# A change to a kernel

A Trainium2 kernel in raw Bass. Each change is traced through the code before it is run; then its result is given, and at the end why.

## The inputs

From the reference program:

~~~python
D_MODEL = 1024
BATCH = 1
SEQ = 256
DEPTH = 1
MEM_LEN = 256
POOL_WINDOWS = (2, 4, 8, 16)
POOL_GROUPS = 4
POOL_GROUP_DIM = D_MODEL // 8
POOL_DIM = POOL_GROUPS * POOL_GROUP_DIM
MLA_HEADS = 8
QK_NOPE_DIM = 128
QK_ROPE_DIM = 64
V_HEAD_DIM = 128
Q_LORA_RANK = 384
KV_LORA_RANK = 256
MLA_V_DIM = MLA_HEADS * V_HEAD_DIM
ROPE_THETA = 10000.0
Q_BLOCK = 128
XATTN_HEADS = 4
XATTN_HEAD_DIM = 128
XATTN_DIM = XATTN_HEADS * XATTN_HEAD_DIM
N_BRANCHES = 3
IN_SPLIT_SIZES = (POOL_DIM, Q_LORA_RANK, KV_LORA_RANK, QK_ROPE_DIM, XATTN_DIM, N_BRANCHES * D_MODEL)
D_IN = sum(IN_SPLIT_SIZES)
N_GROUPS = 4
EXPERTS_PER_GROUP = 8
N_EXPERTS = N_GROUPS * EXPERTS_PER_GROUP
TOP_K = 2
D_EXPERT = D_MODEL // 4
MOE_BLOCK = 128
RMS_EPS = 1e-6
NEG_INF = -1e30
N_HEADS = 16
HEAD_DIM = D_MODEL // N_HEADS
N_MIXERS = 2
CHUNK = 64
LEFT_CHUNKS = 8
BAND = (LEFT_CHUNKS + 1) * CHUNK
REL_CLIP = 128
N_REL = (CHUNK - 1) + REL_CLIP + 1
N_A_LAYERS = (DEPTH + N_MIXERS - 1) // N_MIXERS
def setup_inputs(seed=0):
    out = dict(first_inputs(seed))
    for name, value in second_inputs(seed + 1).items():
        if name != "x":
            out[name + "_2"] = value
    return out
def setup_inputs(seed=0):
    import zlib
    import numpy as np
    out = dict(_drawn_inputs(seed))
    spreads = {}
    factors = {'gate_b': 3.337,
     'mem_norm_g': 2.777,
     'b_router_group': 8.0,
     'b_router_expert': 2.71,
     'g_post_mix_2': 3.501,
     'g_pre_ffn_2': 3.595,
     'g_post_ffn_2': 4.84}
    for name, (base, spread) in spreads.items():
        noise = np.random.default_rng([zlib.crc32(name.encode()), seed]).standard_normal(out[name].shape)
        drawn = base * np.exp(spread * noise) if base else spread * noise
        out[name] = __import__('jax').numpy.asarray(drawn.astype(out[name].dtype))
    for name, factor in factors.items():
        out[name] = (out[name] * factor).astype(out[name].dtype)
    return out
~~~

## The kernel

This version passes the check below. Parts that the changes do not touch are left out, as marked.

~~~python
from contextlib import ExitStack
import numpy as np
import concourse.bass as bass
from concourse import mybir
F = mybir.dt.float32
FR = mybir.dt.float32r
I32 = mybir.dt.int32
ALU = mybir.AluOpType
ACT = mybir.ActivationFunctionType
AX = mybir.AxisListType.X
P = 128
RAW = 7
# ... lines 13 to 15 left out
PIECES = 4
AHEAD = 3
FILL_X = 2
# ... lines 19 to 25 stand in the diff
MAGIC = 12582912.0
ABSENT = 3.0e38
TAKEN = 2.0e38
PI_IN = 3.1415925
TWO_PI_1 = 6.28125
# ... lines 31 to 37 stand in the diff
    c[:, C_ID:C_ID + P] = np.eye(P)
    c[:, C_TRI:C_TRI + P] = np.triu(np.ones((P, P)), 1)
    c[:, C_ONE] = 1.0
    causal = np.where(np.tril(np.ones((P, P))) > 0, 0.0, NEG)
    c[:, C_MASK:C_MASK + P] = causal
    c[:, C_MASK + 2 * P:C_MASK + 3 * P] = causal
    c[:, C_IOTA:C_IOTA + CAP] = np.arange(CAP)
# ... lines 45 to 54 left out
class Points:
# ... lines 56 to 60 left out
    def up(self, name, *key):
        if name not in self.sems:
            self.sems[name] = self.semaphore("p_" + name.replace(" ", "_"))
        n = self.count[name] = self.count.get(name, 0) + 1
        assert self.real or (name, key) not in self.value, (name, key)
        self.value[name, key] = n
        self.latest = (self.sems[name], n)
        return self.sems[name], 1
    def at(self, name, *key):
        return (self.sems[name], self.value[name, key]) if self.real else (None, 1)
    def own(self):
        return self.latest
class Counting:
# ... lines 74 to 76 left out
    wait_ge = then_inc = matmul = transpose = copy = activation = tensor_copy = tensor_tensor = nothing
# ... lines 78 to 81 left out
        self.unit, self.first, self.rows, self.k0, self.last = unit, first, rows, k0, last
class Weights:
    def __init__(self):
        self.units, self.pieces, self.run, self.raws, self.key, self.total = [], [], {}, {}, {}, {}
# ... lines 86 to 98 left out
    def whole(self, key, src):
        self.raws[key], self.key[len(self.units)] = len(self.units), key
        self.units.append((src, tuple(src.shape[1:]), False))
    def plan(self):
        freed = [u for u in range(self.dense_end) if self.units[u][2]]
        self.slot, self.before, self.nth = [0] * self.dense_end, [None] * self.dense_end, []
# ... lines 105 to 124 left out
        for z, (src, _, _) in zip(self.slot, self.units):
# ... lines 126 to 132 left out
    wt = Weights()
# ... lines 134 to 148 left out
    for key, w in (("uk", w_uk), ("uv", w_uv)):
# ... lines 150 to 164 left out
    wt.dense_end, wt.dense_pieces = len(wt.units), len(wt.pieces)
    for g in range(8):
        for key, w in (("eg", w_gate_e), ("eu", w_up_e), ("ed", w_down_e)):
            for n in range(4 * g, 4 * g + 4):
                wt.whole((key, n), w[0, n].rearrange("(p k) n -> p k n", p=P))
    wt.expert_end = len(wt.units)
# ... lines 171 to 182 left out
def whole(steps):
    for _ in steps:
        pass
def beside(main, fill, n):
    for _ in main:
        for _ in range(n):
            next(fill, None)
def build(nc, x, mem, positions, w_in, gate_b, w_uq, w_uk, w_uv, pool_w, w_mem_kv, w_br_pool, w_br_mla,
          w_br_mem, w_out, w_gate_e, w_up_e, w_down_e, w_qkv, w_o, w_gate, w_up, w_down,
          gvec, grow, w_route, b_route, rel_ext, cst, cst_pool, out, force_general=False):
# ... lines 193 to 197 left out
def program(nc, ctx, x, mem, positions, gate_b, gvec, grow, w_route, b_route, rel_ext, cst, out, wt,
            w_gate_e, w_up_e, w_down_e, force_general):
    def sb(name, shape, dt=F):
        return ctx.enter_context(nc.sbuf_tensor(name, shape, dt))
    def sem(name):
        return ctx.enter_context(nc.semaphore(name))
    points = Points(sem)
    up, at, own = points.up, points.at, points.own
    bank = [ctx.enter_context(nc.psum_tensor(f"ps{i}", [P, 512], F)) for i in range(8)]
    raw = sb("raw", [P, RAW, 2048])
    with ExitStack() as rounded:
        wh, wl, fra, frb = (rounded.enter_context(nc.sbuf_tensor(n, s, FR)) for n, s in (
            ("wh", [P, PIECES, 1024]), ("wl", [P, PIECES, 1024]), ("fra", [P, 8192]), ("frb", [P, 4096])))
    ext = sb("ext", [P, EXT, 2048])
    hT = [fra[:, a:a + 2048].rearrange("p (t n) -> p t n", t=8) for a in (0, 2048)]
# ... lines 213 to 218 left out
    X = sb("X", [P, 2, 1024])
    H = sb("H", [P, 2, 1024])
    junk = sb("junk", [P, 1024])
    C = sb("C", [P, C_END])
    G = sb("G", [P, G_END])
# ... lines 224 to 228 left out
    gb = sb("gb", [P, 2, 1024])
    rt = sb("rt", [P, 640])
    flag = sb("flag", [P, 1], I32)
    S = [S3[:, i, :] for i in range(3)]
    scr = S3[:, 0:2, :].rearrange("p a n -> p (a n)")
    PT = [junk[:, 0:512], junk[:, 512:1024]]
    ident = C[:, C_ID:C_ID + P]
    half = st[:, 88:90]
    posf = st[:, 92:94]
    cosb, sinb = cs[:, 0, :, :], cs[:, 1, :, :]
    def rms(name):
        k = st[:, RMS[name]:RMS[name] + 8]
        return k[:, 0:4], k[:, 4:8]
# ... lines 242 to 273 left out
    MO = ext[:, 8, :].rearrange("p (i n) -> p i n", i=2)
    AE = [S[0][:, 0:256], S[1][:, 0:256]]
    AT = [S[0][:, 256:512], S[1][:, 256:512]]
    bias = big[:, 0:4096].rearrange("p (h n) -> p h n", h=16)
    qT = big[:, 4096:6144].rearrange("p (t n) -> p t n", t=8)
    kT = big[:, 6144:8192].rearrange("p (t n) -> p t n", t=8)
# ... lines 280 to 288 left out
    tri, ones = C[:, C_TRI:C_TRI + P], C[:, C_ONE:C_ONE + 1].to_broadcast([P, P])
# ... lines 290 to 309 left out
    s_slot = [sem(f"s_slot{z}") for z in range(RAW + EXT + BIG)]
    def landed(u):
        return s_slot[wt.slot[u]], wt.nth[u]
    def released(u):
        if wt.units[u][2]:
            return at("wl", wt.final[u])
        key = wt.key[u]
        return at("taken", key[0], key[1] // 4) if key[0] in ("eg", "eu", "ed") else at("taken", key)
    s_load = {n: sem("s_" + n) for n in ("mem0", "mem1", "gvec", "cst", "x0", "x1", "pos", "gate0", "gate1", "gffn",
                                         "gfin", "wr", "br", "pm", "pf", "bias", "out")}
    def have(name, n=1):
        return s_load[name], 16 * n
    last = {key: run[-1] for key, run in wt.run.items()}
    LATE = wt.dense_pieces
    branches = [(br, c) for br in (0, 2, 1) for c in range(2)]
# ... lines 325 to 330 stand in the diff
        return at("taken", "poolc") if g == 3 else at("pooled", g)
    def mixed_at(h):
        return at("taken", "poolw") if h == 3 else at("mixed", h)
    def sync(e, real):
        def fetch(u):
            if wt.before[u] is not None:
                e.wait_ge(*released(wt.before[u]))
# ... lines 338 to 342 left out
            else:
                e.dma_start(dst, src).then_inc(s_slot[wt.slot[u]], 16)
        def load(name, dst, src):
            e.dma_start(dst, src).then_inc(s_load[name], 16)
        def gate_bias(n):
# ... lines 348 to 352 left out
            if n == 4:
                e.wait_ge(*at("values", "m", 7))
# ... lines 355 to 422 left out
    def tensor(e, real):
        tenant = {}
        def enter(b, *freed):
            if tenant.get(b):
                e.wait_ge(*at(*tenant[b]))
            tenant[b] = freed
        def warm(n, b, src=None):
            src = C if src is None else src
            enter(b)
            for _ in range(n):
                e.matmul(bank[b][:, 0:P], src[:, 0:P], src[:, 0:P], start=True, stop=True)
        def turn(name, src, nt, banks, ready, freed="lo", only=None):
            n = 0
            for a in range(0, nt, 4) if only is None else only:
                for i in range(2):
                    k = min(4, nt - a)
                    b = banks[n]
                    n += 1
                    enter(b, freed, name, a, i)
                    for point in ready[i]:
                        e.wait_ge(*point)
                    for j in range(k):
                        t = e.transpose(bank[b][:, P * j:P * j + P], src[:, i, P * (a + j):P * (a + j) + P], ident)
                    t.then_inc(*up("turn", name, a, i))
        def two_term(o, pairs, first, final, check=True):
# ... lines 448 to 450 left out
        def tokens(key, d, y, freed, ready=(), later=()):
# ... lines 452 to 472 left out
        def features(key, b0, y, freed, ready=(), later=()):
            yh, yl = y
            m = wt.units[wt.pieces[wt.run[key][0]].unit][1][1] // P
            for q in wt.run[key]:
                p = wt.pieces[q]
                h, l = halves(q)
                for point in ready if p.k0 == 0 else later if p.k0 == 4 else ():
                    e.wait_ge(*point)
                e.wait_ge(*at("wl", q))
                for kk in range(p.rows):
                    for j in range(m):
                        k, sl = p.k0 + kk, slice(P * j, P * j + P)
                        if k == 0 and j % 2 == 0:
                            enter(b0 + j // 2, *freed, j // 2)
                        t = two_term(bank[b0 + j // 2][:, 256 * (j % 2):256 * (j % 2) + 256],
                                     ((h[:, kk, sl], yh[:, k]), (h[:, kk, sl], yl[:, k]), (l[:, kk, sl], yh[:, k])),
                                     k == 0 and j % 2 == 0, k == wt.total[key] - 1, check=False)
                t.then_inc(*up("piece", q))
                yield
# ... lines 492 to 628 left out
        for _ in range(2):
# ... lines 630 to 633 left out
        for _ in range(2):
# ... lines 635 to 662 left out
        def count():
            enter(6, "counted")
            e.matmul(bank[6][:, 64:96], ones, M[:, 0, :], start=True, stop=False)
            e.matmul(bank[6][:, 64:96], ones, M[:, 1, :], start=False, stop=True).then_inc(*up("count"))
        def gather(g):
            z = g % 2
            e.wait_ge(*at("sel", g))
            if g == 0:
                e.wait_ge(*at("h2", 1))
                e.wait_ge(*at("h2 rest"))
# ... lines 673 to 679 left out
        def gather_weights(g):
# ... lines 681 to 684 left out
            t.then_inc(*up("CM turned", g))
# ... lines 686 to 698 left out
        def experts_down(g):
            z = g % 2
            enter(1, "AT", g)
            e.wait_ge(*at("expert a", g))
# ... lines 703 to 708 stand in the diff
            for c in range(2):
                enter(2 + c, ("YE act", "YE dve")[c], g)
                for k in range(2):
# ... lines 712 to 716 left out
        def combine(g):
            for c in range(2):
                e.wait_ge(*at(("YE act", "YE dve")[c], g))
                for i in range(2):
# ... lines 721 to 724 left out
                    if g == 7:
                        t.then_inc(*up("combined", i, c))
            if g < 7:
                t.then_inc(*up("combined", g))
# ... lines 729 to 737 left out
                gather(g + 1)
            experts_down(g)
            combine(g)
# ... lines 741 to 750 stand in the diff
            yield from qk(1, 1)
            yield from qk(3, 0)
            yield from vals(1, 1)
        def r_scores(h, b):
# ... lines 755 to 760 stand in the diff
                             kT[o:o + 64, h // 2, 0:P * (i + 1)], start=True, stop=True)
            t.then_inc(*up("scores", "r", h))
        def r_values(h):
            b = (h // 2) % 2
            if h % 2 == 0:
                enter(6 + b, "finished", "r", h + 1)
            o = 64 * (h % 2)
            e.wait_ge(*at("PT", "r", h))
            causal_values(bank[6 + b][o:o + 64, 0:256], H[:, 0, 64 * h:64 * h + 64],
                          H[:, 1, 64 * h:64 * h + 64], PT[h % 2]).then_inc(*up("values", "r", h))
        def wide(q, acc, freed, y, first, final, ready):
# ... lines 772 to 774 left out
            for i in range(2):
                for c in range(2):
# ... lines 777 to 780 left out
                    t = two_term(bank[2 * c + i][:, :], ((a, wh_), (b, wh_), (a, wl_)), first, final)
                    if final and (i, c) != (1, 1):
                        t.then_inc(*up("piece", q, i, c))
            t.then_inc(*up("piece", q))
        def o_tile(k):
# ... lines 786 to 791 stand in the diff
        for step, _ in enumerate(attention("r", 16, r_scores, causal, r_values)):
            if step < 8:
                for _ in range(FILL_B[step]):
                    next(fill, None)
# ... lines 796 to 813 left out
    def general_tensor(e):
        wg, wu = (v.rearrange("p (k n) -> p k n", k=8) for v in (wg_, wu_))
        wd = wd_.rearrange("p (k n) -> p k n", k=2)
        e.wait_ge(*at("MO", 1, 1))
# ... lines 818 to 840 left out
    def scalar(e, real):
        split, limit_q = [0], [LATE]
        def split_to(n):
            while split[0] <= min(n, limit_q[0] - 1):
                q = split[0]
                p = wt.pieces[q]
# ... lines 847 to 853 stand in the diff
                split[0] += 1
        def stream(key):
            for q in wt.run[key]:
                split_to(q + AHEAD)
                yield
        def square(acc, part, scratch, *point):
            e.activation(scratch[:, 0:part.shape[-1]], part, ACT.Square, accum_out=acc).then_inc(*up("squared", *point))
        def keep(dst, b, key, *point):
            e.wait_ge(*key)
            e.copy(dst, b).then_inc(*up("kept", *point))
        def two(b):
            return bank[b][:, :].rearrange("p (j n) -> p j n", j=2)
        def high(name, dst, nt, banks, gcol, only=None):
            n = 0
            for a in range(0, nt, 4) if only is None else only:
                for i in range(2):
                    k = min(4, nt - a)
                    v = bank[banks[n]][:, 0:k * P].rearrange("p (k n) -> p k n", k=k)
                    n += 1
                    o = dst[:, a:a + k, P * i:P * i + P]
                    e.wait_ge(*at("turn", name, a, i))
                    if gcol is None:
                        t = e.copy(o, v)
                    else:
                        for j in range(k):
                            t = e.activation(o[:, j, :], v[:, j, :], ACT.Copy, scale=G[:, gcol + a + j:gcol + a + j + 1])
                    t.then_inc(*up("hi", name, a, i))
        def attention(name, heads, width, exps, finish):
            for step in range(heads + 3):
                if 0 <= step - 2 < heads:
                    h = step - 2
                    e.wait_ge(*at("turned", name, h))
                    e.copy(PT[h % 2][:, 0:width], bank[5][:, 0:width]).then_inc(*up("PT", name, h))
# ... lines 887 to 898 left out
        def x_exps(h):
            e.wait_ge(*at("maximum", "x", h))
            for i in range(2):
                t = e.activation(S[h % 3][:, 256 * i:256 * i + 256], bank[4][:, 256 * i:256 * i + 256], ACT.Exp,
                                 bias=mx(h)[:, i:i + 1], scale=float(128 ** -0.5), accum_out=sums(h)[0][:, i:i + 1])
# ... lines 904 to 929 left out
        def latents():
# ... lines 931 to 947 left out
            for i in range(2):
                for j in range(2):
                    t = e.activation(ck[0][:, j, P * i:P * i + P], bank[6][:, 256 * i + P * j:256 * i + P * j + P], ACT.Copy,
                                     scale=G[:, G_KV + j:G_KV + j + 1])
# ... lines 952 to 974 left out
        def pooling():
# ... lines 976 to 978 left out
            for g in range(5):
                if g < 4:
                    keep(pT[:, g, :], bank[4 + g % 2][:, 0:256], pooled(g), "pT", g)
                if g:
# ... lines 983 to 985 left out
                    e.copy(yp[0][:, h, :], gts[0][h % 2][:, 0:256]).then_inc(*up("yp hi", h))
        def gate(n):
            yield from stream(("gate", *branches[n]))
            for i, g in enumerate(gts[n // 5]):
                e.wait_ge(*at("biased", n, i))
                e.activation(g, g, ACT.Tanh, scale=0.5).then_inc(*up("tanh", n, i))
# ... lines 992 to 1008 left out
        for _ in range(2):
# ... lines 1010 to 1013 left out
        for _ in range(2):
# ... lines 1015 to 1018 left out
        for c in range(2):
            for i in range(2):
                e.wait_ge(*at("x1", c, i))
                if (c, i) != (0, 0):
                    e.wait_ge(*own())
                square(rms("h2")[0][:, 2 * c + i:2 * c + i + 1], X[:, i, 512 * c:512 * c + 512], junk[:, 0:512], "h2", c, i)
# ... lines 1025 to 1031 stand in the diff
        e.wait_ge(*at("group maximum"))
        for i in range(2):
            t = e.activation(E4[:, i, :], gl[:, i, :], ACT.Exp, bias=ng[:, i, :], accum_out=gs[:, i, :])
        e.wait_ge(*at("expert maximum"))
        for i in range(2):
            t = e.activation(E32[:, i, :], EM[:, i, :], ACT.Exp, bias=nm[:, i, :])
        t.then_inc(*up("route exp"))
        def gather(g):
            e.wait_ge(*at("gathered", g, 0))
            e.copy(XE[g % 2][:, 0:4, :], bank[2][:, :].rearrange("p (j n) -> p j n", j=4)).then_inc(*up("XE act", g))
        gather(0)
        for g in range(8):
# ... lines 1044 to 1049 left out
            e.wait_ge(*at("CM turned", g))
            e.copy(CM[z], bank[1][:, 0:256]).then_inc(*up("CM", g))
            if g < 7:
                gather(g + 1)
            e.wait_ge(*at("AT turned", g))
            e.copy(AT[z], bank[1][:, 0:256]).then_inc(*up("AT", g))
            e.wait_ge(*at("down", g))
            e.copy(YE[0], bank[2][:, :]).then_inc(*up("YE act", g))
        if real:
# ... lines 1059 to 1081 stand in the diff
            yield from vals(1, 1)
        def r_finish(h):
            if h % 2:
# ... lines 1085 to 1091 stand in the diff
        for step, _ in enumerate(attention("r", 16, 384, causal_exps("r"), r_finish)):
            if step < 8:
                for _ in range(FILL_B[step]):
                    next(fill, None)
# ... lines 1096 to 1101 left out
        for i in range(2):
            for c in range(2):
                e.wait_ge(*(at("piece", q_o) if (i, c) == (1, 1) else at("piece", q_o, i, c)))
# ... lines 1105 to 1113 left out
        for c in range(12):
            z = c % 2
            if c < 11:
                whole(stream(("fg", c)))
                e.wait_ge(*at("piece", last["fg", c]))
                if c:
                    e.wait_ge(*at("al", c - 1))
                e.activation(S[0], bank[4 + 2 * z][:, :], ACT.Silu).then_inc(*up("silu", c, 0))
                whole(stream(("fu", c)))
                e.wait_ge(*at("a", c, 0))
                e.copy(ah[z].rearrange("p k n -> p (k n)"), S[1]).then_inc(*up("ah", c))
# ... lines 1125 to 1127 left out
        for i in range(2):
            for c in range(2):
                e.wait_ge(*(at("piece", q_f) if (i, c) == (1, 1) else at("piece", q_f, i, c)))
                e.wait_ge(*(at("squared", "ffn", 1) if (i, c) == (0, 0) else own()))
# ... lines 1132 to 1142 left out
    def vector(e, real):
        split, limit_q = [0], [LATE]
        def split_to(n):
            while split[0] <= min(n, limit_q[0] - 1):
                q = split[0]
                h, l = halves(q)
                e.wait_ge(*at("wh", q))
                e.tensor_tensor(l, piece_view(q), h.bitcast(F), ALU.subtract).then_inc(*up("wl", q))
                split[0] += 1
        def stream(key):
            for q in wt.run[key]:
                split_to(q + AHEAD)
                yield
        def square(acc, part, *point):
# ... lines 1157 to 1163 stand in the diff
            n = 0
            for a in range(0, nt, 4) if only is None else only:
                for i in range(2):
                    k = min(4, nt - a)
                    v = bank[banks[n]][:, 0:k * P].rearrange("p (k n) -> p k n", k=k)
                    n += 1
                    h, l = (d[:, a:a + k, P * i:P * i + P] for d in dst)
                    e.wait_ge(*at("hi", name, a, i))
                    if gcol is None:
                        t = e.tensor_tensor(l, v, h.bitcast(F), ALU.subtract)
                    else:
                        for j in range(k):
                            t = e.scalar_tensor_tensor(l[:, j, :], v[:, j, :], G[:, gcol + a + j:gcol + a + j + 1],
                                                       h[:, j, :].bitcast(F), ALU.mult, ALU.subtract)
                    t.then_inc(*up("lo", name, a, i))
# ... lines 1179 to 1218 left out
        e.wait_ge(*have("mem1"))
# ... lines 1220 to 1225 left out
        e.wait_ge(*have("x1"))
        e.wait_ge(*at("squared dve", "mem"))
        square(rms("x")[0][:, 1:2], X[:, 1, :], "x")
        e.wait_ge(*at("turn", "mem", 4, 1))
        for i in range(2):
            scaled("x", H, X, i)
        e.wait_ge(*have("pos"))
        e.wait_ge(*have("cst"))
# ... lines 1234 to 1238 left out
        for f, shift in ((0, 0.25), (1, 0.0)):
            o = cs[:, f, :, :]
            e.wait_ge(*own())
            e.tensor_scalar(fr[1], fr[0], float(1 / (2 * np.pi)), shift, ALU.mult, ALU.add).then_inc(*up("angle", f, "turns"))
            for c in (MAGIC, -MAGIC):
                e.wait_ge(*own())
                e.tensor_scalar(fr[1], fr[1], c, None, ALU.add).then_inc(*up("angle", f, c))
            for n, c in enumerate((TWO_PI_1, TWO_PI_2, TWO_PI_3)):
                e.wait_ge(*own())
                e.scalar_tensor_tensor(o, fr[1], -c, fr[0] if n == 0 else o, ALU.mult, ALU.add).then_inc(*up("angle", f, n))
            if f == 0:
                e.wait_ge(*own())
                e.tensor_scalar(o, o, float(np.pi / 2), None, ALU.add).then_inc(*up("angle", f, "cosine"))
            e.wait_ge(*own())
            e.tensor_scalar(o, o, PI_IN, -PI_IN, ALU.min, ALU.max).then_inc(*(up("angles") if f else up("angle", f, "in")))
        whole(stream(("mkv", 1)))
        low("x", hT, 8, (4, 5, 6, 7), G_MIX)
        whole(stream("xq"))
# ... lines 1257 to 1263 stand in the diff
            yield from stream("kvd")
# ... lines 1265 to 1271 stand in the diff
                e.tensor_scalar(lat2[:, i, :], src[:, 0:256], rms("kv")[1][:, i:i + 1], None, ALU.mult)
                x1, x2, ct, sn = src[:, 256:288], src[:, 288:320], cosb[:, i, :], sinb[:, i, :]
                e.tensor_tensor(tm[:, 0:32], x1, ct, ALU.mult)
# ... lines 1275 to 1283 left out
            e.wait_ge(*at("hi", "lat2", 0, 1))
            for i in range(2):
# ... lines 1286 to 1289 left out
                t.then_inc(*up("lo", "lat2", 0, i))
            e.memset(krT[0][64:128, :], 0.0)
            e.memset(krT[1][0:64, :], 0.0)
            e.wait_ge(*at("kr turned"))
# ... lines 1294 to 1297 left out
            for i in range(2):
# ... lines 1299 to 1304 left out
                e.wait_ge(*(at("piece", last["uqr"], 0) if i == 0 else at("piece", last["uqr"])))
# ... lines 1306 to 1373 left out
        for _ in range(2):
# ... lines 1375 to 1378 left out
        for _ in range(2):
# ... lines 1380 to 1383 left out
        def first_residual(c, i):
            xs = X[:, i, 512 * c:512 * c + 512]
            e.wait_ge(*(at("piece", last["out", c], 0) if i == 0 else at("piece", last["out", c])))
            e.tensor_tensor(xs, xs, bank[(2, 0)[c] + i][:, :], ALU.add).then_inc(*up("x1", c, i))
        def turned_residual(a, i):
            e.wait_ge(*at("turn", "x1", a, i))
            e.tensor_copy(x1T[:, a:a + 4, P * i:P * i + P],
                          bank[4 + a // 2 + i][:, :].rearrange("p (j n) -> p j n", j=4)).then_inc(*up("x1T", "x1", a, i))
        def gains(c, i):
            k8 = slice(64 * c, 64 * c + 64)
            e.tensor_tensor(H[:, i, :].rearrange("p (k c) -> p k c", k=8)[:, :, k8],
                            X[:, i, :].rearrange("p (c k) -> p k c", k=8)[:, :, k8],
                            gb[:, 0, :].rearrange("p (c k) -> p k c", k=8)[:, :, k8], ALU.mult).then_inc(*up("h2 gains", c, i))
        for i in range(2):
            first_residual(0, i)
        e.wait_ge(*have("wr"))
        e.tensor_tensor(wr, wr, G[:, G_ROUTE:G_ROUTE + 8].unsqueeze(2).to_broadcast([P, 8, 36]), ALU.mult).then_inc(
# ... lines 1401 to 1404 left out
        e.wait_ge(*have("gffn"))
# ... lines 1406 to 1410 left out
        gains(1, 0)
        first_residual(1, 1)
        for i in range(2):
            turned_residual(4, i)
        n_route = [0]
        def routed():
# ... lines 1417 to 1423 stand in the diff
                *up("L", i))
        e.wait_ge(*own())
        e.tensor_reduce(g1, gl, AX, ALU.max).then_inc(*routed())
# ... lines 1427 to 1456 left out
        e.tensor_scalar(PX, M, -1000.0, 1000.0, ALU.mult, ALU.add).then_inc(*routed())
        e.scalar_tensor_tensor(H[:, 1, :].rearrange("p (k c) -> p k c", k=8)[:, :, 64:128],
                               X[:, 1, :].rearrange("p (c k) -> p k c", k=8)[:, :, 64:128], rms("h2")[1][:, 1:2],
                               gb[:, 0, :].rearrange("p (c k) -> p k c", k=8)[:, :, 64:128], ALU.mult,
                               ALU.mult).then_inc(*up("h2 rest"))
# ... lines 1462 to 1479 left out
        def select(g):
            z = g % 2
            s = [sel[z][:, a:a + 128].rearrange("p (e s) -> p e s", e=4) for a in (0, 128, 256, 384)]
            if g > 1:
                e.wait_ge(*at("CM turned", g - 2))
# ... lines 1485 to 1503 left out
        for g in range(8):
# ... lines 1505 to 1511 left out
            e.tensor_tensor(AE[z], AE[z], bank[0][:, 256:512], ALU.mult).then_inc(*up("expert a", g))
            if g < 7:
# ... lines 1514 to 1521 stand in the diff
        if real:
# ... lines 1523 to 1552 stand in the diff
            if h % 2:
                k = h // 2
# ... lines 1555 to 1562 stand in the diff
            if step < 8:
                for _ in range(FILL_B[step]):
                    next(fill, None)
            if step == 7:
                whole(fill)
            if step in TILE_AT:
                k = TILE_AT[step]
                split_to(wt.run["o", k // 2][k % 2] + AHEAD)
# ... lines 1571 to 1577 stand in the diff
                    t.then_inc(*up("normed " + name, i, c))
                e.wait_ge(*own())
                e.tensor_tensor(X[:, i, :], X[:, i, :], H[:, i, :], ALU.add).then_inc(*up("added", name, i))
        add_normed("o", 0, have("pm"))
        for i in range(2):
            scaled("ffn", H, X, i)
        split_to(wt.run["o", 3][1] + AHEAD)
        low("ffn", hT, 8, (4, 5, 6, 7), G_FFN2)
        for c in range(12):
            z = c % 2
            if c < 11:
                whole(stream(("fg", c)))
                whole(stream(("fu", c)))
                e.wait_ge(*at("piece", last["fu", c]))
# ... lines 1592 to 1594 left out
                e.tensor_tensor(S[1], S[0], bank[5 + 2 * z][:, :], ALU.mult).then_inc(*up("a", c, 0))
                e.wait_ge(*at("ah", c))
                e.tensor_tensor(al[z].rearrange("p k n -> p (k n)"), S[1], ah[z].rearrange("p k n -> p (k n)").bitcast(F),
                                ALU.subtract).then_inc(*up("al", c))
# ... lines 1599 to 1601 left out
    def general_vector(e):
        e.wait_ge(*at("YE act", 7))
        e.wait_ge(*at("MO", 1, 1))
        e.tensor_copy(WC, W).then_inc(f_end, 1)
        e.wait_ge(f_end, 1)
        e.tensor_copy(MO, X[:, :, :]).then_inc(f_end, 1)
        e.wait_ge(f_end, 2)
        e.sem_clear(f_end)
        with e.Fori(0, 32):
# ... lines 1611 to 1616 left out
            for i in range(2):
                for c in range(2):
                    o = MO[:, i, 512 * c:512 * c + 512]
                    e.scalar_tensor_tensor(o, bank[2 + 2 * i + c][:, :], WC[:, i, 0:1], o, ALU.mult,
                                           ALU.add).then_inc(f_end, 1)
# ... lines 1622 to 1628 left out
    def gpsimd(e, real):
        def root(name, i, width, n=1, more=False):
            ss, r = rms(name)
            if more:
                e.tensor_tensor(ss[:, i:i + n], ss[:, i:i + n], ss[:, i + 2:i + 2 + n], ALU.add).then_inc(*up("sum", name, i))
                e.wait_ge(*own())
# ... lines 1635 to 1643 stand in the diff
            root(name, 0, 1024)
            e.wait_ge(*at("squared dve", name))
            root(name, 1, 1024)
        for name, width in (("q", 384), ("kv", 256)):
            e.wait_ge(*at("squared", name, 1))
# ... lines 1649 to 1661 stand in the diff
            e.wait_ge(*at("squared", "o", i, 1))
            root("o", i, 1024, more=True)
        for i in range(2):
            e.wait_ge(*at("squared", "ffn", i))
            root("ffn", i, 1024)
        for i in range(2):
            e.wait_ge(*at("squared", "out", i, 1))
# ... lines 1669 to 1674 left out
    block = ctx.enter_context(nc.Block())
    @block.sync
    def _(e):
# ... lines 1678 to 1680 left out
    def _(e):
# ... lines 1682 to 1684 left out
    def _(e):
# ... lines 1686 to 1688 left out
    def _(e):
# ... lines 1690 to 1692 left out
    def _(e):
        points.begin()
        gpsimd(e, True)
def kernel(**inputs):
# ... lines 1697 to 1706 left out
    rel_ext = np.stack([rel_ext[:, 127 - p:383 - p] for p in range(P)])
    route = np.concatenate([a["w_router_group"][0], a["w_router_expert"][0]], axis=1)
    arrays = {
        "x": a["x"], "mem": a["mem"], "positions": np.ascontiguousarray(a["positions"].reshape(2, P).T),
        "w_in": a["w_in"], "gate_b": a["gate_b"], "w_uq": a["w_uq"], "w_uk": a["w_uk"], "w_uv": a["w_uv"],
        "pool_w": a["pool_w"], "w_mem_kv": a["w_mem_kv"], "w_br_pool": a["w_br_pool"], "w_br_mla": a["w_br_mla"],
        "w_br_mem": a["w_br_mem"], "w_out": a["w_out"], "w_gate_e": a["w_gate_e"], "w_up_e": a["w_up_e"],
# ... lines 1714 to 1720 stand in the diff
        "b_route": np.ascontiguousarray(np.concatenate([a["b_router_group"], a["b_router_expert"]], axis=1)),
        "rel_ext": np.ascontiguousarray(rel_ext), "cst": c, "cst_pool": pool,
    }
# ... lines 1724 to 1730 left out
~~~

## The check

Each version is built for the chip and then run in the instruction-level simulator with its race detector on. The run must end, and the outputs must be finite and agree with the reference within bounds. A version can fail by a data race, a semaphore race, a deadlock, NaN or inf, wrong values, a read of memory that it has not written, or a refusal by the build. The simulator fills memory that was never written with NaN and refuses most reads of bytes that still belong to an earlier tile. The race detector takes semaphore waits and drains, with what follows from them, as order. Queue order serves between TensorE's matmuls and transposes, except in the row-tile case below; on another engine it does not order a compute instruction's write after an earlier compute instruction's read, whatever the distance. It also counts as data races, when nothing orders them, two engines on one PSUM bank and 32-partition quadrant, reads included; two matmuls from different row tiles of one tiling mode into one bank and quadrant; and two Pool instructions in which different Q7 cores both read or both write the same 16 partitions, the cores being counted from each operand's start partition. A wait on an engine's compute instruction covers its earlier compute instructions. Most reads of SBUF or PSUM bytes last written under another tensor's name are refused, padding included.

## Change 1, to the kernel above

~~~diff
--- before.py
+++ after.py
@@ -19,7 +19,7 @@
 FILL_M = 2
 FILL_B = (2, 1, 2, 1, 2, 1, 2, 1)
 TILE_AT = {7: 0, 8: 1, 10: 2, 12: 3, 14: 4, 15: 5, 18: 6}
-WARM = (24, 16, 32, 18)
+WARM = (24, 16, 12, 18)
 CAP = 32
 NEG = -1.0e30
 EPS = 1e-6
@@ -31,7 +31,7 @@
 TWO_PI_2 = float(np.float32(2 * np.pi - 6.28125))
 TWO_PI_3 = float(2 * np.pi - 6.28125 - float(np.float32(2 * np.pi - 6.28125)))
 C_ID, C_TRI, C_ONE, C_MASK, C_IOTA, C_RANK, C_INVF, C_END = np.cumsum([0, 128, 128, 1, 384, 32, 32, 32]).tolist()
-G_MIX, G_MEM, G_Q, G_KV, G_POOL, G_MIX2, G_FFN2, G_ROUTE, G_END = np.cumsum([0, 8, 8, 3, 2, 4, 8, 8, 8]).tolist()
+G_MIX, G_MEM, G_Q, G_KV, G_POOL, G_MIX2, G_FFN2, G_ROUTE, G_FIN, G_END = np.cumsum([0, 8, 8, 3, 2, 4, 8, 8, 8, 8]).tolist()
 RMS = {n: 8 * i for i, n in enumerate(("mem", "x", "q", "kv", "h2", "fin", "pre", "o", "ffn", "out"))}
 def shape_constants():
     c = np.zeros((P, C_END), np.float32)
@@ -325,6 +325,13 @@
     f_go, f_w, f_t, f_h, f_g, f_s, f_a, f_y, f_end, f_done = (
         sem(n) for n in ("f_go", "f_w", "f_t", "f_h", "f_g", "f_s", "f_a", "f_y", "f_end", "f_done"))
     limit = -1 if force_general else CAP
+    rr, q_scale = rms("pre")[1][:, 2:4], rms("fin")[1][:, 2:4]
+    krow = rt[:, 64:320]
+    diag = rt[:, 320:576]
+    turned_rows = [S[i].rearrange("p (k n) -> p k n", k=4) for i in range(2)]
+    under_split = {wt.key[u][0:1] + (wt.key[u][1] // 4,): u
+                   for u in range(wt.expert_end) for z in range(4)
+                   if wt.slot[u] == RAW + z and RAW + z not in wt.slot[u + 1:wt.expert_end]}
     def causal_parts(s):
         return s[:, 0:128], s[:, 128:384]
     def pooled(g):
@@ -703,6 +710,8 @@
             for k in range(2):
                 t = e.transpose(bank[1][:, P * k:P * k + P], AE[z].rearrange("p (c k) -> p k c", k=2)[:, k, :], ident)
             t.then_inc(*up("AT turned", g))
+            if g == 7:
+                warm(WARM[2], 3)
             for n in range(4):
                 e.wait_ge(*landed(wt.raws["ed", 4 * g + n]))
             e.wait_ge(*at("AT", g))
@@ -741,10 +750,11 @@
         if real:
             with e.If(flag_value > limit):
                 general_tensor(e)
-        warm(WARM[2], 0)
-        turn("pre", H, 8, (4, 5, 6, 7), [[at("scaled", "pre", i)] for i in range(2)])
+        for c in range(2):
+            turn("pre", MO, 8, (2 * c, 2 * c + 1), [[at("MO", i, c)] for i in range(2)], freed="gained", only=(4 * c,))
         def qk(c, d):
-            yield from features(("qkv", c), 2 * d, hT, ("kept", "qk", c), [at("lo", "pre", 0, 1)], [at("lo", "pre", 4, 1)])
+            yield from features(("qkv", c), 2 * d, hT, ("kept q" if c < 2 else "kept k", c),
+                                [at("lo", "pre", 0, 1)], [at("lo", "pre", 4, 1)])
         def vals(c, d):
             yield from tokens(("qkv", 4 + c), d, hT, ("kept", "v2", c))
         def second_half():
@@ -755,6 +765,7 @@
             enter(b, "masked", "r", h)
             if h % 8 == 0:
                 e.wait_ge(*at("kept", "v2", h // 8, 1))
+                e.wait_ge(*at("kept k", 2 + h // 8, 1))
             o = 64 * (h % 2)
             for i in range(2):
                 t = e.matmul(causal_parts(bank[b])[i], qT[o:o + 64, h // 2, P * i:P * i + P],
@@ -786,6 +797,11 @@
             wide(wt.run["o", k // 2][k % 2], 0, "normed o", (mT[0][:, k, :], mT[1][:, k, :]), k == 0, k == 7,
                  at("finished", "r", 2 * k + 1))
         whole(qk(0, 0))
+        enter(6, "krow")
+        e.wait_ge(*at("diag"))
+        for i in range(2):
+            t = e.matmul(bank[6][:, P * i:P * i + P], ones, diag[:, P * i:P * i + P], start=True, stop=True)
+        t.then_inc(*up("krow turned"))
         whole(qk(2, 1))
         whole(vals(0, 0))
         fill = second_half()
@@ -847,7 +863,8 @@
                 if p.first == 0:
                     e.wait_ge(*landed(p.unit))
                 if q == LATE:
-                    e.wait_ge(*at("combined", 1, 1))
+                    for u in under_split.values():
+                        e.wait_ge(*released(u))
                 if q >= PIECES:
                     e.wait_ge(*at("piece", q - PIECES))
                 e.copy(halves(q)[0], piece_view(q)).then_inc(*up("wh", q))
@@ -1025,7 +1042,7 @@
             if c == 0:
                 whole(out1)
         e.wait_ge(*at("h2 gains", 1, 0))
-        e.wait_ge(*at("root", "h2", 0))
+        e.wait_ge(*at("factor", "h2", 0))
         for i in range(2):
             v = H[:, 0, :] if i == 0 else H[:, 1, :].rearrange("p (k c) -> p k c", k=8)[:, :, 0:64]
             e.activation(v, v, ACT.Copy, scale=rms("h2")[1][:, i:i + 1]).then_inc(*up("h2", i))
@@ -1059,23 +1076,30 @@
             with e.If(flag_value > limit):
                 general_scalar(e)
         limit_q[0] = len(wt.pieces)
-        e.wait_ge(*at("MO", 0, 1))
-        square(rms("fin")[0][:, 0:1], MO[:, 0, :], H[:, 0, :], "fin", 0)
-        split_to(LATE)
-        for i in range(2):
-            e.wait_ge(*at("block 1", i))
-            e.wait_ge(*(at("squared", "fin", 0) if i == 0 else at("squared", "pre", 0)))
-            square(rms("pre")[0][:, i:i + 1], X[:, i, :], junk, "pre", i)
-        high("pre", hT[0], 8, (4, 5, 6, 7), G_MIX2)
+        split_to(LATE + 1)
+        def high_rows(a):
+            for i in range(2):
+                e.wait_ge(*at("gained", "pre", a, i))
+                e.copy(hT[0][:, a:a + 4, P * i:P * i + P], turned_rows[i]).then_inc(*up("hi", "pre", a, i))
+        high_rows(0)
+        split_to(LATE + 2)
+        high_rows(4)
+        for i in range(2):
+            e.wait_ge(*(at("MO", 1, 1) if i == 0 else own()))
+            square(rms("fin")[0][:, i:i + 1], MO[:, i, :], junk, "fin", i)
         def qk(c, d):
             yield from stream(("qkv", c))
-            for j in range(2):
-                keep((qT, kT)[c // 2][:, 4 * (c % 2) + 2 * j:4 * (c % 2) + 2 * j + 2, :], two(2 * d + j),
-                     at("piece", last["qkv", c]), "qk", c, j)
+            for j in range(2 if c < 2 else 0):
+                e.wait_ge(*at("piece", last["qkv", c]))
+                e.copy(qT[:, 4 * c + 2 * j:4 * c + 2 * j + 2, :], two(2 * d + j)).then_inc(*up("kept q", c, j))
         def vals(c, d):
             yield from stream(("qkv", 4 + c))
             for i in range(2):
-                keep(H[:, i, 512 * c:512 * c + 512], bank[2 * d + i][:, :], at("piece", last["qkv", 4 + c]), "v2", c, i)
+                e.wait_ge(*at("piece", last["qkv", 4 + c]))
+                if (c, i) == (0, 0):
+                    e.wait_ge(*at("factors"))
+                e.activation(H[:, i, 512 * c:512 * c + 512], bank[2 * d + i][:, :], ACT.Copy, scale=rr[:, i:i + 1]).then_inc(
+                    *up("kept", "v2", c, i))
         def second_half():
             yield from qk(1, 1)
             yield from qk(3, 0)
@@ -1085,7 +1109,14 @@
                 k = h // 2
                 e.wait_ge(*at("values", "r", h))
                 e.copy(mT[0][:, k, :], bank[6 + k % 2][:, 0:256]).then_inc(*up("out hi", "r", h))
-        whole(qk(0, 0))
+        first = qk(0, 0)
+        for _ in range(2):
+            next(first)
+        for i in range(2):
+            e.wait_ge(*at("block 1", i))
+            e.wait_ge(*own())
+            square(rms("pre")[0][:, i:i + 1], X[:, i, :], junk, "pre", i)
+        whole(first)
         whole(qk(2, 1))
         whole(vals(0, 0))
         fill = second_half()
@@ -1157,7 +1188,7 @@
             e.tensor_tensor_reduce(scr[:, 0:part.shape[-1]], part, part, 1.0, 0.0, ALU.mult, ALU.add, acc).then_inc(
                 *up("squared dve", *point))
         def scaled(name, dst, src, i):
-            e.wait_ge(*at("root", name, i))
+            e.wait_ge(*at("factor", name, i))
             e.tensor_scalar(dst[:, i, :], src[:, i, :], rms(name)[1][:, i:i + 1], None, ALU.mult).then_inc(
                 *up("scaled", name, i))
         def low(name, dst, nt, banks, gcol, only=None):
@@ -1257,7 +1288,7 @@
         def latents():
             yield from stream("qd")
             yield
-            e.wait_ge(*at("root", "q", 0))
+            e.wait_ge(*at("factor", "q", 0))
             for i in range(2):
                 e.tensor_scalar(lat[:, i, :], bank[2 + i][:, 0:384], rms("q")[1][:, i:i + 1], None, ALU.mult).then_inc(
                     *up("lat", i))
@@ -1265,7 +1296,7 @@
             low("lat", cq, 3, (6, 7), G_Q)
             yield True
             yield True
-            e.wait_ge(*at("root", "kv", 0))
+            e.wait_ge(*at("factor", "kv", 0))
             e.wait_ge(*at("sines"))
             for i in range(2):
                 src, tm = bank[i], L3[2][:, 128 * i:128 * i + 128]
@@ -1417,7 +1448,7 @@
             n_route[0] += 1
             return up("route", n_route[0])
         e.wait_ge(*have("br"))
-        e.wait_ge(*at("root", "h2", 0))
+        e.wait_ge(*at("factor", "h2", 0))
         for i in range(2):
             e.wait_ge(*at("logits", i))
             e.scalar_tensor_tensor(L[:, i, :], bank[2 + i][:, 0:36], rms("h2")[1][:, i:i + 1], brow, ALU.mult, ALU.add).then_inc(
@@ -1514,8 +1545,8 @@
                 gather(g + 1)
             e.wait_ge(*at("taken", "ed", g))
             e.tensor_copy(YE[1], bank[3][:, :]).then_inc(*up("YE dve", g))
-        for i in range(2):
-            for c in range(2):
+        for c in range(2):
+            for i in range(2):
                 cols = slice(512 * c, 512 * c + 512)
                 e.wait_ge(*at("combined", i, c))
                 e.tensor_tensor(MO[:, i, cols], X[:, i, cols], bank[4 + 2 * i + c][:, :], ALU.add).then_inc(*up("MO", i, c))
@@ -1523,30 +1554,44 @@
             with e.If(flag_value > limit):
                 general_vector(e)
         limit_q[0] = len(wt.pieces)
-        e.wait_ge(*at("MO", 1, 1))
-        square(rms("fin")[0][:, 1:2], MO[:, 1, :], "fin")
-        split_to(LATE)
-        e.wait_ge(*have("gfin"))
-        for i in range(2):
-            e.wait_ge(*at("root", "fin", i))
-            e.scalar_tensor_tensor(X[:, i, :], MO[:, i, :], rms("fin")[1][:, i:i + 1], gb[:, 1, :], ALU.mult,
-                                   ALU.mult).then_inc(*up("block 1", i))
-        for i in range(2):
-            scaled("pre", H, X, i)
-        low("pre", hT, 8, (4, 5, 6, 7), G_MIX2)
-        def qk(c):
+        def low_rows(a):
+            gain = G[:, G_MIX2 + a:G_MIX2 + a + 4].unsqueeze(2).to_broadcast([P, 4, P])
+            for i in range(2):
+                e.wait_ge(*at("turn", "pre", a, i))
+                if a:
+                    e.wait_ge(*at("lo", "pre", 0, i))
+                else:
+                    e.wait_ge(*at("gains"))
+                e.tensor_tensor(turned_rows[i], bank[a // 2 + i][:, :].rearrange("p (k n) -> p k n", k=4), gain,
+                                ALU.mult).then_inc(*up("gained", "pre", a, i))
+            split_to(LATE + a // 4)
+            for i in range(2):
+                l, h = (t[:, a:a + 4, P * i:P * i + P] for t in (hT[1], hT[0]))
+                e.wait_ge(*at("hi", "pre", a, i))
+                e.tensor_tensor(l, turned_rows[i], h.bitcast(F), ALU.subtract).then_inc(*up("lo", "pre", a, i))
+        low_rows(0)
+        low_rows(4)
+        def qk(c, d):
             yield from stream(("qkv", c))
+            for j in range(2 if c > 1 else 0):
+                e.wait_ge(*at("piece", last["qkv", c]))
+                if (c, j) == (2, 0):
+                    e.wait_ge(*at("krow"))
+                e.tensor_tensor(kT[:, 4 * c + 2 * j - 8:4 * c + 2 * j - 6, :],
+                                bank[2 * d + j][:, :].rearrange("p (j n) -> p j n", j=2),
+                                krow.unsqueeze(1).to_broadcast([P, 2, 256]), ALU.mult).then_inc(*up("kept k", c, j))
         def second_half():
-            yield from qk(1)
-            yield from qk(3)
+            yield from qk(1, 1)
+            yield from qk(3, 0)
             yield from stream(("qkv", 5))
         def r_soften(h):
             s, b = causal_parts(S[h % 3]), causal_parts(bank[4])
             e.wait_ge(*at("scores", "r", h))
             if h == 0:
                 e.wait_ge(*at("bias masked"))
-            e.scalar_tensor_tensor(s[0], b[0], 0.125, bias[:, h, 128:256], ALU.mult, ALU.add)
-            e.scalar_tensor_tensor(s[1], b[1], 0.125, bias[:, h, :], ALU.mult, ALU.add).then_inc(*up("masked", "r", h))
+            e.scalar_tensor_tensor(s[0], b[0], q_scale[:, 0:1], bias[:, h, 128:256], ALU.mult, ALU.add)
+            e.scalar_tensor_tensor(s[1], b[1], q_scale[:, 1:2], bias[:, h, :], ALU.mult, ALU.add).then_inc(
+                *up("masked", "r", h))
             e.wait_ge(*own())
             causal_maximum("r", h)
         def r_finish(h):
@@ -1555,8 +1600,24 @@
                 e.wait_ge(*at("out hi", "r", h))
                 e.tensor_tensor(mT[1][:, k, :], bank[6 + k % 2][:, 0:256],
                                 mT[0][:, k, :].bitcast(F), ALU.subtract).then_inc(*up("finished", "r", h))
-        whole(qk(0))
-        whole(qk(2))
+        first = qk(0, 0)
+        for _ in range(2):
+            next(first)
+        e.wait_ge(*have("gfin"))
+        for i in range(2):
+            e.wait_ge(*at("factor", "fin", i))
+            e.scalar_tensor_tensor(X[:, i, :], MO[:, i, :], rms("fin")[1][:, i:i + 1], gb[:, 1, :], ALU.mult,
+                                   ALU.mult).then_inc(*up("block 1", i))
+        whole(first)
+        e.wait_ge(*at("factors"))
+        for i in range(2):
+            t = e.tensor_scalar(diag[:, P * i:P * i + P], ident, rr[:, i:i + 1], None, ALU.mult)
+        t.then_inc(*up("diag"))
+        second = qk(2, 1)
+        next(second)
+        e.wait_ge(*at("krow turned"))
+        e.tensor_copy(krow, bank[6][:, 0:256]).then_inc(*up("krow"))
+        whole(second)
         whole(stream(("qkv", 4)))
         fill = second_half()
         for step, _ in enumerate(attention("r", 16, r_soften, causal_parts, r_finish)):
@@ -1571,7 +1632,7 @@
         def add_normed(name, row, ready):
             e.wait_ge(*ready)
             for i in range(2):
-                e.wait_ge(*at("root", name, i))
+                e.wait_ge(*at("factor", name, i))
                 for c in range(2):
                     t = e.scalar_tensor_tensor(H[:, i, 512 * c:512 * c + 512], bank[2 * c + i][:, :],
                                                rms(name)[1][:, i:i + 1], gb[:, row, 512 * c:512 * c + 512], ALU.mult, ALU.mult)
@@ -1635,9 +1696,12 @@
             e.tensor_scalar(ss[:, i:i + n], ss[:, i:i + n], 1.0 / width, EPS, ALU.mult, ALU.add).then_inc(
                 *up("mean", name, i))
             e.wait_ge(*own())
-            e.tensor_tensor(r[:, i:i + n], ss[:, i:i + n], half[:, 0:n], ALU.pow).then_inc(*up("root", name, i))
+            e.tensor_tensor(r[:, i:i + n], ss[:, i:i + n], half[:, 0:n], ALU.pow).then_inc(*up("factor", name, i))
         e.memset(gb[:, 0, 0:P], 0.0).then_inc(*up("zeroed"))
         e.memset(half, -0.5).then_inc(*up("half"))
+        e.wait_ge(*have("gvec"))
+        e.tensor_tensor(G[:, G_MIX2:G_MIX2 + 8], G[:, G_MIX2:G_MIX2 + 8], G[:, G_FIN:G_FIN + 8], ALU.mult).then_inc(
+            *up("gains"))
         e.wait_ge(*own())
         for name in ("mem", "x"):
             e.wait_ge(*at("squared", name, 0))
@@ -1649,13 +1713,16 @@
             root(name, 0, width, 2)
         e.wait_ge(*at("squared", "h2", 1, 1))
         root("h2", 0, 1024, 2, more=True)
-        e.wait_ge(*at("squared", "fin", 0))
-        root("fin", 0, 1024)
-        e.wait_ge(*at("squared dve", "fin"))
-        root("fin", 1, 1024)
+        for i in range(2):
+            e.wait_ge(*at("squared", "fin", i))
+            root("fin", i, 1024)
         for i in range(2):
             e.wait_ge(*at("squared", "pre", i))
             root("pre", i, 1024)
+        e.wait_ge(*own())
+        e.tensor_tensor(rr, rms("fin")[1][:, 0:2], rms("pre")[1][:, 0:2], ALU.mult).then_inc(*up("both factors"))
+        e.wait_ge(*own())
+        e.tensor_scalar(q_scale, rr, 0.125, None, ALU.mult).then_inc(*up("factors"))
         e.wait_ge(*have("bias"))
         e.memset(bias[0:64, :, 192:256], NEG).then_inc(*up("bias masked"))
         for i in range(2):
@@ -1714,7 +1781,7 @@
         "w_down_e": a["w_down_e"], "w_qkv": a["w_qkv_2"], "w_o": a["w_o_2"], "w_gate": a["w_gate_2"],
         "w_up": a["w_up_2"], "w_down": a["w_down_2"],
         "gvec": cols("mix_norm_g", "mem_norm_g", "q_norm_g", "kv_norm_g", "pool_scale", "g_pre_mix_2", "g_pre_ffn_2",
-                     "ffn_norm_g"),
+                     "ffn_norm_g", "final_norm_g"),
         "grow": np.ascontiguousarray(np.stack([a["ffn_norm_g"][0], a["final_norm_g"], a["g_post_mix_2"][0],
                                                a["g_post_ffn_2"][0]])),
         "w_route": np.ascontiguousarray(route.reshape(8, P, 36).transpose(1, 0, 2)).reshape(P, 288),
~~~

### Trace

1. The diff, hunk by hunk.
 - `WARM[2]` goes from 32 to 12.
 - `G_FIN` adds 8 columns to `G`; `gvec` gains `final_norm_g`.
 - New views: `rr`, `q_scale` (spare `st` columns), `krow`, `diag` (`rt` 64:320, 320:576), `turned_rows` (`S[0]`, `S[1]`), and the map `under_split`.
 - Tensor: the warm matmuls move to bank 3 in `experts_down(7)`. `turn("pre")` reads `MO` into banks 0-3. `qk` frees by "kept q"/"kept k". `r_scores` waits for "kept k". A `krow` matmul goes to bank 6.
 - Scalar: the piece `LATE` wait changes; `high_rows`, both "fin" squares, "kept q" and scaled values; "pre" squares sit inside `qk(0,0)`.
 - Vector: MO order, `low_rows`, "kept k", `q_scale`, a later "block 1", `diag`, `krow`.
 - Pool: "gains", both roots, "both factors", "factors"; "root" becomes "factor".

2. Algebra. Formerly the input was (MO·rfin·gfin)·rpre·gmix2. Now `hT` carries MO·gmix2·gfin, with per-token factor rr = rfin·rpre. V is scaled by `rr[:, i:i+1]` with tokens on partitions. K is feature-major, so it is multiplied by `krow` along the free axis. Q is left alone and the score row is scaled by `q_scale` = 0.125·rr. `causal_parts(bank[b])[i]` holds queries P*i on partitions, and part 0 uses column 0, part 1 column 1. The product is the same, and the bias is added after the scale as before.

3. `krow`: `ones` as lhsT and `diag` as rhs give out[m,n] = sum over k of diag[k,n] = rr[n] on all 128 partitions. The second start=True in bank 6 clears bits, not data, as the Trainium skill's PSUM page states; nothing accumulates there, so columns 0:128 survive.

4. Warm matmuls at g=7. Does bank 3 still belong to a reader? `enter(3)` waits for the bank's recorded tenant, then stores an empty tuple. `enter(3, "YE dve", 7)` then finds nothing to wait for, but only TensorE has written in between, with full row tiles. Closed.

5. `turn("pre")`. c=0: a=0, i=0 to bank 0, i=1 to bank 1. c=1: a=4 to banks 2 and 3. `low_rows(a)` reads `bank[a // 2 + i]`: 0, 1, 2, 3. They match. Columns 512c of `MO` need `("MO", i, c)`, which is what each call waits for. The MO loop is now c outer, with (1,1) still last, so waits on ("MO",1,1) cover the others. `combine(7)` also increments with c outer.

6. `turned_rows` reuses `S[0]`, `S[1]`. Old readers are the AE transposes and the AT matmuls of groups 6 and 7, which precede `combine(7)`; "gained" waits for turn, later in the TensorE queue. For a=4, the overwrite waits for `at("lo", "pre", 0, i)`, which itself waited for "hi" (0,i): both the ScalarE read and the VectorE read have ended.

7. `G` product. Pool waits for `gvec`, then increments "gains"; `low_rows(0)` waits for it before reading `G_MIX2`. Other readers of `G` use other columns. The `own()` after it now names "gains", and covers the earlier `memset(half)`.

8. Early split. `wh`, `wl`, `fra`, `frb` were allocated in an ExitStack that closes before `ext`, so `ext` lies over them: `wh` is 4096 floats = slots 0 and 1, `wl` slots 2 and 3. `under_split` picks the last unit in slots RAW..RAW+3, and ScalarE waits for each "taken" at q == LATE. VectorE writes `wl` only after "wh". `hT` is ext slots 4 and 5; ScalarE and VectorE write it after "gained"/"hi", which follow `turn`, which follows MO and `combine(7)`. All expert matmuls are done by then. Deduplication by (kind, group) loses nothing, since one "taken" serves the group.

9. Deadlock at the start of the late part. ScalarE splits LATE, LATE+1, does `high_rows(0)`, splits LATE+2, `high_rows(4)`. VectorE does gained(0), splits LATE, lo(0), gained(4), splits LATE+1, lo(4). Each wait points to an earlier item of the other queue. ScalarE then squares "fin", and the first `next` splits LATE+3, the second LATE+4, needing piece LATE, which needs lo(0,1) and `wl` LATE. VectorE makes the same two splits, then "block 1" waits for factor fin, whose squares preceded those splits. ScalarE waits for "block 1", squares "pre", and goes on. No cycle.

10. `diag` and `krow`. VectorE's `diag` waits for "factors"; Pool needs both "pre" squares, issued before ScalarE's `whole(first)`. TensorE finishes `qk(0,0)` with `wl` up to LATE+3, waits for `diag`, and issues the matmuls. VectorE's one `next(second)` needs a split whose predecessor piece is in `qk(0,0)`, if qkv 2 follows qkv 0 in the piece order (those lines are left out). Then "krow turned", then the copy. The first "kept k" waits for "krow". Closed.

11. Bank 6: `enter(6, "krow")` waits for the old tenant, and `r_values` enters bank 6 after "krow". Banks 0-3: qk(0,0) takes 0 and 1, qk(2,1) 2 and 3, vals(0,0) 0 and 1, qk(1,1) 2 and 3, qk(3,0) 0 and 1, vals(1,1) 2 and 3; each freed name has exactly one incrementing engine.

12. Are q, k and v all covered at the scores? h=0 waits for v2(0,1), a ScalarE point after kept q(0,·), and for kept k(2,1). h=8 waits for v2(1,1), after kept q(1,·), and for kept k(3,1). kT indices: c=2 gives 0:2 and 2:4, c=3 gives 4:6 and 6:8. VectorE reaches kept k(3) at fill step 9 (attention step 5); TensorE's eighth fill piece is in step 4. No cycle.

13. "block 1" writes X after the MO adds read it on the same engine. Turn(4,1) waited for all four MO points, and VectorE waited for it, so the write is ordered. `junk`: the first "fin" square follows MO(1,1); each next one waits for `own()`. The attention values overwrite H only after the last expert gather. `mT` may lie over `MO`, but its writer runs after the squares on its own queue and after "block 1" was awaited.

14. Pool: rr waits for `own()` after the last root, q_scale waits for rr. Their columns 2:4 are untouched by `root("fin"/"pre")`, which use 0 and 1. V scaling waits for "factors" at (0,0), and VectorE waited before `diag`.

15. Not visible: the other tenants of `rt` 64:576, the body of `cols`, the sync queue's late loads, and the end of the general branch, after which TensorE now reads `MO` directly. No printed line shows a fault in them.

16. Weighing: no fault follows from the printed lines. The riskiest new access is the early write of `wh` under expert slots 0 and 1, closed by `for u in under_split.values(): e.wait_ge(*released(u))`. Next is the reuse of `turned_rows`, closed by the wait on lo(0,i). The forecast is a pass, with the left-out lines of step 15 as the remaining doubt.

Verdict before the run: it passes the check (chance of passing: 77 in 100).

### Result

The version passed the check. It also gave the right result on a Trainium2 chip.

## Why change 1 passed

A near version failed with a data race:

~~~text
RaceCondition: Single-core race (core 0)
READ(rt) without proper synchronization with prior op WRITE(rt) which is DVE instruction #446, but this READ is only synchronized with DVE instructions through #445.
Prior Instruction I-7552 : DVE TensorCopy wait:S[p_krow_turned]>=1 out=[dt.float32@rt_set+64:[[640, 128], [1, 256]]] in=[dt.float32@ps6_set:[[512, 128], [1, 256]]]  update:S[p_krow]++1
Current Instruction I-7560 : DVE TensorTensor wait:S[p_piece]>=111 out=[dt.float32@big_set+6144:[[9984, 128], [1, 512]]] in=[dt.float32@ps2_set:[[512, 128], [1, 512]], dt.float32@rt_set+64:[[640, 128], [0, 2], [1, 256]]] op=AluOpType.mult  update:S[p_kept_k]++1
~~~

From that version to this one:

~~~diff
--- before.py
+++ after.py
@@ -1546,6 +1546,4 @@
             e.wait_ge(*at("taken", "ed", g))
             e.tensor_copy(YE[1], bank[3][:, :]).then_inc(*up("YE dve", g))
-        limit_q[0] = len(wt.pieces)
-        split_to(LATE)
         for c in range(2):
             for i in range(2):
@@ -1556,4 +1554,5 @@
             with e.If(flag_value > limit):
                 general_vector(e)
+        limit_q[0] = len(wt.pieces)
         def low_rows(a):
             gain = G[:, G_MIX2 + a:G_MIX2 + a + 4].unsqueeze(2).to_broadcast([P, 4, P])
@@ -1566,4 +1565,5 @@
                 e.tensor_tensor(turned_rows[i], bank[a // 2 + i][:, :].rearrange("p (k n) -> p k n", k=4), gain,
                                 ALU.mult).then_inc(*up("gained", "pre", a, i))
+            split_to(LATE + a // 4)
             for i in range(2):
                 l, h = (t[:, a:a + 4, P * i:P * i + P] for t in (hT[1], hT[0]))
@@ -1571,5 +1571,4 @@
                 e.tensor_tensor(l, turned_rows[i], h.bitcast(F), ALU.subtract).then_inc(*up("lo", "pre", a, i))
         low_rows(0)
-        split_to(LATE + 1)
         low_rows(4)
         def qk(c, d):
@@ -1577,4 +1576,6 @@
             for j in range(2 if c > 1 else 0):
                 e.wait_ge(*at("piece", last["qkv", c]))
+                if (c, j) == (2, 0):
+                    e.wait_ge(*at("krow"))
                 e.tensor_tensor(kT[:, 4 * c + 2 * j - 8:4 * c + 2 * j - 6, :],
                                 bank[2 * d + j][:, :].rearrange("p (j n) -> p j n", j=2),
~~~

The easiest place to break is `krow`. VectorE writes it with `e.tensor_copy(krow, bank[6][:, 0:256])` and reads it again in the `kT` multiply. Queue order does not cover that read. The rule comes from the message and the stated check, which off TensorE takes only waits and drains, with what follows from them, as order. The skill's VectorE page also says that DRAIN does not make a same-engine read-after-write safe.

The near version lacked `if (c, j) == (2, 0): e.wait_ge(*at("krow"))`. Its I-7560 reads `rt_set+64` after waiting only for `S[p_piece]>=111`, which covers DVE through #445, while I-7552 is #446. The piece wait looks as if it should help, because TensorE needs `wl`. But `next(second)` already issues the split of piece first+3 before the copy. If a qkv key has four pieces, as the code suggests, the last `wl` that the key needs is likely #445, just before the copy. Later splits feed later keys.

In this version the first multiply waits for `krow`, and the following ones come after that wait.

On the chip, three `wl` subtractions would likely stand between copy and read, and the skill page says that one intervening DVE operation removed the measured staleness. Harm there is therefore unclear, and the near version on a chip is not run.

The trace in hindsight. The forecast was right. Step 10 decided it: it follows `diag`, the bank 6 matmuls and the copy, and closes with 'The first "kept k" waits for "krow"', which is the line whose absence the near run punishes. It does not say why a VectorE read needs a wait on a VectorE write, and step 16 ranks the `wh` and `turned_rows` reuse higher.

One detail of step 9 is false: VectorE does not make "the same two splits" as ScalarE. It had split only up to LATE+1, so its two `next` calls issue three splits, LATE+2, LATE+3 and LATE+4. The conclusion that there is no cycle stands. Step 10 rested on the left-out piece order, step 13 guessed where `mT` lies, and step 15 listed `cols`, the late loads and the end of the general branch. The pass settles the first two for this check and the loads used; the general branch may not have been taken.

To carry over. When a factor is computed into SBUF and read later on the same VectorE queue, find a wait that reaches the writing instruction itself. A wait on TensorE work covers it only if that work, or TensorE work before it, needed the write itself or something VectorE issued after it.
